# A change to a kernel

A Trainium2 kernel in raw Bass. Each change is traced through the code before it is run; then its result is given, and at the end why.

## The inputs

From the reference program:

~~~python
D_MODEL = 1024
BATCH = 1
SEQ = 1024
DEPTH = 2
GRID_W = 64
CTX_LEN = 256
NORM_EPS = 1e-6
ROPE_BASE = 10000.0
Q_BLOCK = 128
MLA_HEADS = 6
MLA_Q_RANK = 256
MLA_KV_RANK = 128
MLA_NOPE = 64
MLA_ROPE = 32
MLA_V = 64
MLA_WIDTH = MLA_HEADS * MLA_V
MLA_SCALE = (MLA_NOPE + MLA_ROPE) ** -0.5
SWA_HEADS = 6
SWA_KV_HEADS = 2
SWA_REP = SWA_HEADS // SWA_KV_HEADS
SWA_HEAD_DIM = 64
SWA_WINDOW = 128
SWA_WIDTH = SWA_HEADS * SWA_HEAD_DIM
SWA_SCALE = SWA_HEAD_DIM ** -0.5
CONV_CH = 256
CONV_K = 3
MIX_WIDTH = MLA_WIDTH + SWA_WIDTH + CONV_CH
IN_SPLITS = (MLA_Q_RANK, MLA_KV_RANK, MLA_ROPE, SWA_WIDTH, SWA_KV_HEADS * SWA_HEAD_DIM, SWA_KV_HEADS * SWA_HEAD_DIM, CONV_CH, CONV_CH, CONV_CH)
IN_WIDTH = sum(IN_SPLITS)
N_EXPERTS = 16
EXPERT_FF = 512
EC_CAPACITY_FACTOR = 2
N_MOD = 6
DEPTH_2 = 1
CHUNK = 64
PLE_DIM = 256
ROPE_THETA = 10000.0
GLA_HEADS = 4
GLA_WIDTH = D_MODEL // 2
GLA_DK = GLA_WIDTH // 2 // GLA_HEADS
GLA_DV = GLA_WIDTH // GLA_HEADS
GLA_GATE_RANK = 16
def setup_inputs(seed=0):
    out = dict(first_inputs(seed))
    for name, value in second_inputs(seed + 1).items():
        if name != "x":
            out[name + "_2"] = value
    return out
def setup_inputs(seed=0):
    import zlib
    import numpy as np
    out = dict(_drawn_inputs(seed))
    spreads = {}
    factors = {'norm1_g': 4.116,
     'mla_q_norm_g': 8.0,
     'mla_kv_norm_g': 8.0,
     'swa_sink': 8.0,
     'norm2_g': 4.761,
     'b_a_2': 2.957,
     'lam_q2_2': 8.0,
     'lam_k2_2': 8.0,
     'norm_ple_2': 3.056}
    for name, (base, spread) in spreads.items():
        noise = np.random.default_rng([zlib.crc32(name.encode()), seed]).standard_normal(out[name].shape)
        drawn = base * np.exp(spread * noise) if base else spread * noise
        out[name] = __import__('jax').numpy.asarray(drawn.astype(out[name].dtype))
    for name, factor in factors.items():
        out[name] = (out[name] * factor).astype(out[name].dtype)
    return out
~~~

## The kernel

This version passes the check below. Parts that the changes do not touch are left out, as marked.

~~~python
from contextlib import ExitStack, contextmanager
import math
import numpy as np
import concourse.bass as bass
from concourse import mybir
F32 = mybir.dt.float32
F32R = mybir.dt.float32r
BF16 = mybir.dt.bfloat16
U32 = mybir.dt.uint32
I32 = mybir.dt.int32
ALU = mybir.AluOpType
ACT = mybir.ActivationFunctionType
AX = mybir.AxisListType
P = 128
D = 1024
KD = D // P
# ... lines 17 to 22 left out
NE, FF = 16, 512
CAP_L, CAP_C = 2 * NLAT // NE, 2 * NCTX // NE
SLOTS = CAP_L + CAP_C
# ... lines 26 to 33 left out
HT0 = XT0 + KD * NTS
# ... lines 35 to 38 left out
SEL0 = ARENA - 160
def sl(i, n=1):
    return bass.ds(i, n)
# ... lines 42 to 45 left out
        self.eng, self.sem, self.n, self.base = eng, sem, 0, 0
# ... lines 47 to 55 left out
        self.rows = dram("rows", NT, D)
        self.shares = dram("shares", EARLY_SHARES, P, NLAT)
        self.moe = [dram(f"moe{l}", NT, D) for l in range(LAYERS)]
        self.arena_at, self.tensors = (nc.sbuf_base + 31) // 32 * 32, {}
        ctx.enter_context(nc.sbuf_tensor("arena", [P, ARENA], F32))
        self.psum = ctx.enter_context(nc.psum_tensor("psum", [P, 8 * 512], F32))
        self.bank = [self.psum[:, 512 * b:512 * (b + 1)] for b in range(8)]
        self.pools = [[ctx.enter_context(nc.semaphore(f"stage{k}_{i}")) for i in range(48)] for k in range(2)]
        self.swdge = [[ctx.enter_context(nc.semaphore(f"rows{l}_{i}")) for i in range(11)] for l in range(LAYERS)]
# ... lines 65 to 67 left out
        self.ident = const("ident", [P, P])
# ... lines 69 to 84 left out
        for r0, r1 in ((XT0, HT0), (HT0, PR0), (PR0, ARENA)):
# ... lines 86 to 104 left out
    def part(self, off, *shape):
        return self.at(off, *shape, dt=F32R)
    def keep_busy(self, pe, n, bank=7):
        for _ in range(n):
            pe.matmul(self.bank[bank][:, 0:3 * P], self.bmask[:, 2 * P:3 * P], self.bmask[:, 0:3 * P],
                      start=True, stop=True, skip_group_check=True)
    @contextmanager
    def stage(self):
        nc = self.nc
        mine, before = self.pools[self.turn % 2], self.pools[(self.turn + 1) % 2]
        left = list(mine)
        with nc.Block(no_gpsimd_drain=True) as block:
            if self.turn:
                @block.gpsimd
                def _(pool):
                    pool.sem_clear(range(before[0].num, before[-1].num + 1))
            yield block, (lambda n=1: left.pop(0) if n == 1 else [left.pop(0) for _ in range(n)])
        self.turn += 1
# ... lines 123 to 129 left out
    ring = k.at(wring, 2, KT * wide)
# ... lines 131 to 137 left out
        def _(sp):
            if before:
                before(sp, pre)
            def body(i, first, js=(0, 1)):
                for j in js:
                    if not first:
                        sp.wait_ge(full[j * C + C - 1], i)
                    sp.dma_start(ring[:, j, :], w_tile(2 * i + j)).then_inc(loaded[j], 16)
            halves(sp, M, body)
# ... lines 147 to 179 left out
            def _(act):
                drain(act, "act")
        if "dve" in engines:
            @block.vector
            def _(dve):
                drain(dve, "dve")
# ... lines 186 to 191 left out
def pick(T, m, t0, n, rows=slice(0, P)):
# ... lines 193 to 195 left out
def tile_of(W, m):
    if isinstance(m, int):
        return W[m]
    return W[sl(m)].rearrange("a p n -> p (a n)")
class Modulation:
    GROUPS, G = 12, 4
    def __init__(self, k, l, sem, ring, rows, banks, columns, groups, slots=4):
        self.k, self.l, self.range, self.slots = k, l, groups, slots
        self.ring, self.rows = k.at(ring, slots, KD * 512), k.at(rows, 2, 512)
        self.banks, self.columns = banks, columns
        self.loaded, self.made, self.taken, self.turned, self.own = sem(slots), sem(), sem(), sem(), sem()
# ... lines 207 to 214 left out
        for kt in range(KD):
# ... lines 216 to 237 left out
        at = l * 6 * KD
# ... lines 239 to 249 left out
        self.m, self.first, self.n = m, first, len(m.range)
# ... lines 251 to 271 left out
        def _(sp):
            sp.dma_start(x[:, :], a["cond"]).then_inc(ld2, 16)
            sp.dma_start(k.ident[:, :], a["ident"]).then_inc(ld, 16)
            sp.dma_start(k.vec[:, :], a["vec"]).then_inc(ld, 16)
            sp.dma_start(k.bmask[:, :], a["band_mask"]).then_inc(ld, 16)
            for g in range(6):
                m.load_one(sp, g)
            sp.dma_start(k.at(XN0, KD, NT), a["x"]).then_inc(xin, 16)
            sp.wait_ge(xin, 16)
        @block.tensor
        def _(pe):
            pe.wait_ge(cond_set, 2)
            pe.wait_ge(ld, 48)
            for g in range(6):
                m.multiply_one(pe, g)
                if g:
                    m.turn_one(pe, g - 1)
            m.turn_one(pe, 5)
        @block.scalar
        def _(act):
            act.wait_ge(ld2, 16)
            act.activation(e[:, :], x[:, :], ACT.Exp, scale=-1.0).then_inc(ex, 1)
            for g in range(6):
                m.take_one(act, g)
# ... lines 296 to 319 left out
    def __init__(self, k, sem, src, dst, KT, chunks, gain, shift, at_, width=D, each=False, parts=None,
                 parked=None, banks=range(8)):
        self.k, self.src, self.dst, self.gain, self.shift, self.width = k, src, dst, gain, shift, width
# ... lines 323 to 332 left out
        sq, rs, src, dst, work, upto = self.sq, self.rs, self.src, self.dst, self.work, self.upto
# ... lines 334 to 353 left out
        for c, (t0, n, kts) in enumerate(work):
# ... lines 355 to 360 left out
        for c, (t0, n, kts) in enumerate(self.work if self.parts else []):
# ... lines 362 to 381 left out
        k, rs, src, dst = self.k, self.rs, self.src, self.dst
        link = Links(dve, self.own)
        for c, (t0, n, kts) in enumerate(self.work):
# ... lines 385 to 408 left out
        self.src, self.KT, self.chunks, self.parts = src, KT, chunks, parts
# ... lines 410 to 432 left out
def norm(k, src, dst, KT, chunks, gain, shift, at_=FREE0, width=D, each=False):
# ... lines 434 to 440 left out
    def __init__(self, k, sem, src, chunks, gain, parts, ring, r, banks, first=None, width=D, slots=8, place=lambda c, kt: KD * c + kt + 1):
        self.RING, self.place = slots, place
        self.k, self.src, self.chunks, self.gain, self.parts, self.width = k, src, chunks, gain, parts, width
        self.sq, self.r, self.banks = k.at(ring, self.RING, 512), r, banks
        self.first = first
# ... lines 446 to 449 left out
        for kt in kts:
# ... lines 451 to 453 left out
        for kt in kts:
# ... lines 455 to 485 left out
        bank = lambda w: self.k.bank[self.banks[self.sums_of * c + w]][:, 0:n]
# ... lines 487 to 513 left out
    raw, lo, hi = k.at(wring, 2, D), k.part(wring, 2, D), k.part(whi, 2, D)
    with k.stage() as (block, sem):
        loaded, full, free = sem(2), sem(4), sem(4)
        w_hi, w_lo, sent = sem(), sem(), sem()
        S = scaled(sem)
# ... lines 519 to 521 left out
        def _(sp):
            for n in range(M):
                if n >= 2:
                    sp.wait_ge(full[2 * (n % 2) + 1], n // 2)
                sp.dma_start(raw[:, n % 2, :], w_tile(n)).then_inc(loaded[n % 2], 16)
                if sync_work:
                    sync_work(sp, n, S, sent)
# ... lines 529 to 553 left out
        def _(pool):
            S.pool(pool)
# ... lines 556 to 611 left out
    raw, lo = k.at(wring, 2, W), k.part(wring, 2, W)
    hi = k.part(wring + 2 * W if whi is None else whi, 2, W)
    with k.stage() as (block, sem):
        loaded, full, free = sem(2), sem(2 * C), sem(2 * C)
        w_hi, w_lo, pre = sem(), sem(), sem()
# ... lines 617 to 622 left out
        def _(sp):
            for n in range(M):
                j = n % 2
                if n >= 2:
                    sp.wait_ge(full[j * C + C - 1], n // 2)
                sp.dma_start(raw[:, j, :], w_tile(n)).then_inc(loaded[j], 16)
                if n == 1:
                    if before:
                        before(sp, pre)
                if extra and n:
                    extra.sync(sp, n)
# ... lines 634 to 672 left out
        def _(act):
            def split(n):
                act.wait_ge(loaded[n % 2], 16 * (n // 2) + 16)
                if n >= 2:
                    act.wait_ge(full[n % 2 * C + C - 1], n // 2)
                act.activation(hi[:, n % 2, :], raw[:, n % 2, :], ACT.Copy).then_inc(w_hi, 1)
            drain(act, "act", split)
        @block.vector
        def _(dve):
            def split(n):
                dve.wait_ge(w_hi, n + 1)
                dve.tensor_tensor(lo[:, n % 2, :], raw[:, n % 2, :], hi[:, n % 2, :].bitcast(F32), ALU.subtract).then_inc(w_lo, 1)
            drain(dve, "dve", split)
            if extra:
                extra.m.finish(dve)
# ... lines 688 to 698 left out
    turned = [SK, SQ, SQ + 1, SQ + 2]
# ... lines 700 to 702 left out
        ld, swapped, used, tfull, own, z, y = [sem() for _ in range(7)]
        @block.sync
        def _(sp):
            for dst, src in ((cos, "swa_cos"), (sin, "swa_sin"), (mcos, "mla_cos"), (msin, "mla_sin"), (swap, "swap32")):
                sp.dma_start(dst, k.a[src]).then_inc(ld, 16)
# ... lines 708 to 720 left out
        def _(act):
            for g in range(3):
                act.wait_ge(tfull, g + 1)
                n = min(4, NT // P - 4 * g)
                act.activation(SV[:, 8 * g:8 * g + 2 * n, 0:64], k.bank[g][:, 0:n * P].rearrange("p (a b) -> p a b", b=64), ACT.Copy)
        @block.gpsimd
        def _(pool):
            pool.memset(SV[:, :, 64:P], 1.0)
            for f in range(2):
                t0 = seq[0][0]
                pool.tensor_tensor(PR[:, CC + f, t0:NT], PR[:, CC + f, t0:NT], PR[:, CU + f, t0:NT], ALU.mult).then_inc(z, 1)
            for f in range(2):
                pool.wait_ge(y, f + 1)
                t0 = seq[0][0]
                pool.tensor_tensor(MIX[:, 6 + f, t0:NT], PR[:, CU + f, t0:NT], PR[:, CB + f, t0:NT], ALU.mult)
# ... lines 736 to 787 left out
    half = lambda g: slice(64 * g, 64 * g + 64)
    sums = lambda n: k.bank[6 + n % 2][:, 0:H * WIDE].rearrange("p (h c) -> p h c", c=WIDE)
    with k.stage() as (block, sem):
        k_hi, k_lo, q_hi, q_lo, s_full, nb_set, p_set, sk_set, own = [sem() for _ in range(9)]
        t_full, pt_a, pt_b, pv_done, args_set, o_out, blank, backed, placed = [sem() for _ in range(9)]
# ... lines 793 to 823 left out
            def turned(u):
                pe.wait_ge(p_set, u + 1)
                if u:
                    pe.wait_ge(pt_a, u)
                    pe.wait_ge(pt_b, second(u)) if second(u) else None
                for t in range(tiles(u)):
                    mm = pe.transpose(k.bank[4 + t // 4][:, (t % 4) * P:(t % 4 + 1) * P], pr[:, u % 2, t * P:(t + 1) * P], k.ident[:, :])
                    if t == min(4, tiles(u)) - 1 or t == 4:
                        mm.then_inc(t_full, 1)
# ... lines 833 to 864 left out
        def _(pool):
            for g in range(2):
                pool.memset(klo[half(1 - g), g, :].bitcast(F32), 0.0).then_inc(blank, 1)
# ... lines 868 to 989 left out
        k_in, q_in, v_in, tab_in, full, turned, ones_set, ready = [sem() for _ in range(8)]
        out = {"act": sem(), "dve": sem()}
        @block.sync
        def _(sp):
            sp.dma_start(wk, k.a["w_uk"][l].rearrange("m p n -> p m n")).then_inc(k_in, 16)
            sp.dma_start(wq, k.a["w_uq"][l].rearrange("m p (k n) -> p m k n", k=2)).then_inc(q_in, 16)
            sp.dma_start(table, k.a["kr_table"]).then_inc(tab_in, 16)
            sp.dma_start(wv, k.a["w_uv"][l]).then_inc(v_in, 16)
# ... lines 998 to 1054 left out
        def _(pool):
            pool.memset(V[:, :, 64:P], 1.0).then_inc(ones_set, 1)
            pool.wait_ge(ones_set, 1)
            for y, x in enumerate(rotated):
                kind, m, t0, n = items[x]
                pool.wait_ge(turned, y + 1)
                pool.wait_ge(out["dve"], upto("dve", x))
                pool.tensor_tensor(QT[64:96, m, t0:t0 + n], QT[64:96, m, t0:t0 + n], tmp[64:96, y % 3, :], ALU.add).then_inc(ready, 1)
def latent_attention(k, l, with_ctx):
    QT, KT, V, MIX = k.at(XT0, 6, NT), k.at(KT0, 6, NT), k.at(V0, NT // P * 6, P), k.at(HT0, KD, NT)
    H, R, LAG, ROW = 6, 4, 2, MLA_ROW
# ... lines 1066 to 1085 left out
    S_BANK, C_BANK, O_BANK, M_BANK = (0, 1, 2), (3, 4), (5, 6), 7
# ... lines 1087 to 1094 left out
        lo, hi, last = upto[mine[0]], upto[mine[-1] + 1], units[u][3] - 2
        cut = lambda x: lo + min(hi - lo, -(-(hi - lo) * min(x, last) // last))
# ... lines 1097 to 1102 left out
        c_full, p_set, d_done, rec_set, o_out, own = [sem() for _ in range(6)]
# ... lines 1104 to 1262 left out
def residual(k, M, KT, chunks, w_tile, rhs, gate, before=None, wring=FREE0, make=None, put=None, beside=None):
# ... lines 1264 to 1274 left out
def token_parts(k, hi, lo, stride=NT, t1=0):
# ... lines 1276 to 1288 left out
def project_in(k, l, with_ctx):
    X, PR, MIX = k.at(XN0, KD, NT), k.at(PR0, 15, NT), k.at(HT0, KD, NT)
# ... lines 1291 to 1306 left out
    M = len(order)
# ... lines 1308 to 1311 left out
    first = 0 if with_ctx else NCTX
    q_parts = [(0, NCTX), (NCTX, 512), (NCTX + 512, 512)] if with_ctx else [(NCTX, 512), (NCTX + 512, 512)]
    at = {m: n for n, m in enumerate(order)}
    KV_SUMS, TURN, Q_SUMS = 3, 5, 6
    last = 3 * ((M - 1) % 2) + 2
    acc = k.moe[l] if with_ctx else k.moe[l][NCTX:NT, :]
    shifts = k.mods[:, l * 6 * KD:l * 6 * KD + KD, :]
    with k.stage() as (block, sem):
        loaded, full, free, w_hi, w_lo = sem(2), sem(6), sem(6), sem(), sem()
# ... lines 1321 to 1323 left out
        turned, own_sv, z, y = sem(), sem(), sem(), sem()
        zeroed, cleared = k.swdge[l][6], sem()
        S = Scaled(k, sem, lambda kt, t0, n: X[:, kt, t0:t0 + n], ALL, gain, parts, PR0, r, (6, 7, 6), slots=16,
                   place=lambda c, kt: 2 * kt + c + 1 if c < 2 else 2 * KD + kt + 1)
# ... lines 1328 to 1596 left out
    with_ctx = l < LAYERS - 1
# ... lines 1598 to 1603 left out
def selected(k):
    s = k.at(SEL0, 8, NE)
    return s[:, 0, :].bitcast(U32), s[:, 1, :].bitcast(U32), s[:, 2, :], s[:, 3, :]
def route(k, l, with_ctx):
# ... lines 1608 to 1617 left out
    rows = [k.at(p, D) for p in (o + wide_o + 4 * D, o + wide_o + 5 * D, o + 3600)]
# ... lines 1619 to 1621 left out
    rl, rc, al, ac = selected(k)
# ... lines 1623 to 1629 left out
    SUM, AFF, BACK, LISTS = 3, 2, 2, (4, 5, 3)
# ... lines 1631 to 1637 left out
    with k.stage() as (block, sem):
# ... lines 1639 to 1641 left out
        sub, ex, aff, afft, top, back, own, late, turned = [sem() for _ in range(9)]
# ... lines 1643 to 1660 left out
                    sp.dma_start(to[:, 0:4096], tile_of(k.a["w_gate"], l * NE + j)).then_inc(w_gu, 16)
                    sp.dma_start(to[:, 4096:8192], tile_of(k.a["w_up"], l * NE + j)).then_inc(w_gu, 16)
                    sp.dma_start(to[:, 8192:12288], tile_of(k.a["w_down"], l * NE + j)).then_inc(w_d, 16)
# ... lines 1664 to 1841 left out
        def _(pool):
            for m, t in enumerate(tiles):
                w = 1 if t < CT else 0
                if m == 0:
                    pool.wait_ge(sh_out, 2 * len(sets))
                pool.wait_ge(row_out, 2 * m + 2)
                pool.tensor_tensor(rows[m % 3], rows[m % 3], SH[:, w, :], ALU.add).then_inc(added, 1)
        @block.vector
        def _(dve):
# ... lines 1851 to 1872 left out
            sums = k.bank[SUM][:, 32 * t_first:32 * NT // P].rearrange("p (t e) -> p t e", e=32)
            dve.tensor_scalar(r.rearrange("p (t a) -> p t a", a=1), sums[:, :, NE:NE + 1], 1.0 / D, EPS, ALU.mult, ALU.add).then_inc(meaned, 1)
# ... lines 1875 to 1883 left out
            dve.tensor_tensor(s, s, wide(st[:, 0, 0:n]), ALU.subtract).then_inc(sub, 1)
# ... lines 1885 to 1893 left out
            for c0 in range(0, CAP_L, 8):
# ... lines 1895 to 1897 left out
                link(dve.max_index(idx[rows_, c0:c0 + 8].bitcast(U32), v8, w))
                if c0 + 8 < CAP_L:
                    link(dve.match_replace(w, v8, w, -1.0))
            if with_ctx:
                link(dve.tensor_copy(idxf[ctx_rows, 0:CAP_C], idx[ctx_rows, 0:CAP_C].bitcast(U32)))
            dve.tensor_copy(idxf[0:32 + NE, :], idx[0:32 + NE, :].bitcast(U32)).then_inc(top, 1)
            dve.wait_ge(turned, 1)
            front, back_, b0 = k.bank[LISTS[0]], k.bank[LISTS[1]], k.bank[BACK]
            dve.tensor_copy(later, back_[:, 0:2 * NE]).then_inc(late, 1)
            if with_ctx:
                dve.tensor_copy(rc[0:CAP_C, :], k.bank[LISTS[2]][0:CAP_C, 0:NE])
                dve.tensor_copy(ac[0:CAP_C, :], k.bank[LISTS[2]][0:CAP_C, NE:2 * NE])
            dve.wait_ge(back, 1)
            link(dve.tensor_copy(al, b0[:, NE:2 * NE]))
            link(dve.tensor_scalar(best[:, 0, :], b0[:, 0:NE], float(W2), None, ALU.add))
            link(dve.tensor_tensor(best[:, 1, :], front[:, NE:2 * NE], al, ALU.is_ge))
            link(dve.tensor_tensor(al, front[:, NE:2 * NE], al, ALU.max))
            link(dve.tensor_tensor(best[:, 2, :], front[:, 0:NE], best[:, 0, :], ALU.subtract))
            link(dve.tensor_tensor(best[:, 2, :], best[:, 2, :], best[:, 1, :], ALU.mult))
            link(dve.tensor_tensor(best[:, 2, :], best[:, 2, :], best[:, 0, :], ALU.add))
# ... lines 1918 to 1924 stand in the diff
    side = (0, 1) if with_ctx else (1, 0)
    xg, xc = k.at(o, 2, D), k.at(o + 2 * D, 2, D)
    xgT = k.at(o + 4 * D, 2, KD, SLOTS)
    hid = k.at(o + 4 * D + 2 * KD * SLOTS, 2, 4, SLOTS)
    o2 = o + 4 * D + 2 * KD * SLOTS + 8 * SLOTS
    sg, ys, yc = k.at(o2, 2, SLOTS), k.at(o2 + 2 * SLOTS, 2, D), k.at(o2 + 2 * SLOTS + 2 * D, 2, D)
    aslot = k.at(SEL0 + 5 * NE, 2)
    slots = k.at(SEL0 + 4 * NE, 6)
    rl, rc, al, ac = selected(k)
    N2 = NE // 2
    per = 512 // W
    groups = [(g, min(per, KD - g)) for g in range(0, KD, per)]
    GA, GV = [g for g in range(len(groups)) if g % 2 == 0], [g for g in range(len(groups)) if g % 2]
    acc = k.moe[l]
    YF = 3 if with_ctx else 2
    yt = k.at(o2 + 2 * SLOTS + 4 * D, D)
    assert o2 + 2 * SLOTS + 5 * D <= SEL0
    assert o2 + 2 * SLOTS + 6 * D <= SEL0
    thirds = not with_ctx
    raw_hid, hid_hi, hid_lo = k.at(o + 2 * D, 2, SLOTS), k.part(o + 2 * D + 2 * SLOTS, 4, SLOTS), k.part(o + 2 * D + 6 * SLOTS, 4, SLOTS)
    down_hi, down_lo = k.part(o2 + 2 * SLOTS + 2 * D, 4 * D), k.part(HT0, 2, 12 * 1024)[:, :, 8192:12288]
    pieces = [slice(2 * D * m, 2 * D * m + 2 * D) for m in range(2)]
    lslot = [slots[:, j:j + 1].bitcast(U32) for j in range(2)]
    cslot = [slots[0:CAP_C, 2 + j:3 + j].bitcast(U32) for j in range(2)]
    lout, cout = slots[:, 4:5].bitcast(U32), slots[0:CAP_C, 5:6].bitcast(U32)
    def pairs(eng, body):
        body(0, True, False)
        with eng.Fori(1, N2 - 1) as i:
            body(i, False, False)
        body(N2 - 1, False, True)
    with k.stage() as (block, sem):
        idx_set, out_idx, aff_set, gate_set = [sem() for _ in range(4)]
        w_gu, w_d = k.swdge[l][7:9], k.swdge[l][9:11]
        gate = k.at(SEL0 + 5 * NE + 4, 9)
        g0, g1, gc0, gc1, s_done, sc_done = k.swdge[l][:6]
        g_in, gc_in = (g0, g1), (gc0, gc1)
        t_full, x_act, x_dve, gu_full, silu, hid_in, y_full, y_act, y_dve, yt_set = [sem() for _ in range(10)]
        gated, h_hi, d_hi, d_lo = [sem() for _ in range(4)]
        @block.sync
        def _(sp):
            def body(i, first, last):
                for j in range(2):
# ... lines 1967 to 1971 left out
                    sp.dma_start(ring[:, side[j], 0:4096], tile_of(k.a["w_gate"], l * NE + e)).then_inc(w_gu[j], 16)
                    sp.dma_start(ring[:, side[j], 4096:8192], tile_of(k.a["w_up"], l * NE + e)).then_inc(w_gu[j], 16)
                    if not first:
                        sp.wait_ge(y_full, YF * (e - 1))
                    sp.dma_start(ring[:, side[j], 8192:12288], tile_of(k.a["w_down"], l * NE + e)).then_inc(w_d[j], 16)
            pairs(sp, body)
        @block.gpsimd
        def _(pool):
            def hold(pool):
                held[0] = held[0] % 8 + 1
                pool.tensor_tensor(gate[:, held[0]:held[0] + 1], gate[:, 0:1], gate[:, 0:1], ALU.mult)
            held = [0]
            pool.memset(gate, 0.0).then_inc(gate_set, 1)
            pool.wait_ge(gate_set, 1)
            def gather(e, j, steady):
# ... lines 1987 to 2000 left out
            def body(i, first, last):
                for j in range(2):
# ... lines 2003 to 2012 left out
                    pool.indirect_dma_start(acc, bass.IndirectOffsetOnAxis(ap=lout, axis=0), ys[:, j, :], None,
                                            compute_op=ALU.add).then_inc(s_done, 16)
                    if with_ctx:
# ... lines 2016 to 2022 left out
                        pool.indirect_dma_start(acc, bass.IndirectOffsetOnAxis(ap=cout, axis=0), yc[0:CAP_C, j, :], None,
                                                compute_op=ALU.add).then_inc(sc_done, 16)
# ... lines 2025 to 2029 left out
        def _(pe):
# ... lines 2031 to 2053 left out
            def body(i, first, last):
                for j in range(2):
# ... lines 2056 to 2074 left out
                    def down(bank, c0, c1, half):
                        for kt in range(4):
                            w0 = 8192 + kt * D + half * 512
                            if thirds:
                                w, to = slice(kt * D + half * 512, kt * D + half * 512 + 512), k.bank[bank][0:CAP_L, :]
# ... lines 2080 to 2086 left out
                    old = not (first and j == 0)
                    if with_ctx:
                        if old:
                            pe.wait_ge(y_dve, 2 * e)
                        for kt in range(4):
                            for half in range(2):
                                w0, r0 = 8192 + kt * D + half * 512, 64 * half + 32 * (kt % 2)
# ... lines 2094 to 2108 left out
        def _(act):
# ... lines 2110 to 2113 left out
            def body(i, first, last):
                for j in range(2):
# ... lines 2116 to 2133 left out
                    act.activation(aslot[:, j:j + 1], al[:, sl(e)], ACT.Copy).then_inc(aff_set, 1)
                    act.wait_ge(aff_set, e + 1)
                    if not first:
                        act.wait_ge(s_done, 16 * (e - 1))
                    for h in range(2):
                        act.wait_ge(y_full, YF * e + h + (2 if with_ctx else 1))
                        act.activation(ys[:, j, 512 * h:512 * h + 512], k.bank[5 + h][:, :], ACT.Copy,
                                       scale=aslot[:, j:j + 1]).then_inc(y_act, 1)
            pairs(act, body)
        @block.vector
        def _(dve):
            def low_part(e, m):
                dve.wait_ge(h_hi, 4 * e + m + 1)
                dve.tensor_tensor(hid_lo[:, m, 0:W], raw_hid[:, m % 2, 0:W], hid_hi[:, m, 0:W].bitcast(F32), ALU.subtract).then_inc(hid_in, 1)
            take_x(dve, 0, 0, GV, x_dve)
            def body(i, first, last):
                for j in range(2):
                    e = 2 * i + j
                    for m in range(4):
                        dve.wait_ge(silu, 4 * e + m + 1)
# ... lines 2154 to 2159 left out
                        dve.tensor_tensor(raw_hid[:, m % 2, 0:W], sg[:, m % 2, 0:W], k.bank[m % 2][:, W:2 * W],
                                          ALU.mult).then_inc(gated, 1)
                        if m:
                            low_part(e, m - 1)
                        if m in (1, 2):
                            dve.wait_ge(d_hi, 2 * e + m)
                            w = pieces[m - 1]
                            dve.tensor_tensor(down_lo[:, side[j], w], ring[:, side[j], 8192:12288][:, w], down_hi[:, w].bitcast(F32), ALU.subtract).then_inc(d_lo, 1)
                    if thirds:
                        low_part(e, 3)
                    if not (last and j == 1):
                        take_x(dve, e + 1, 1 - j, GV, x_dve)
                    if with_ctx:
                        if not first:
                            dve.wait_ge(sc_done, 16 * (e - 1))
                        dve.wait_ge(y_full, YF * e + 1)
                        for h in range(2):
                            cut, t = slice(512 * h, 512 * h + 512), yt[0:CAP_C, 512 * h:512 * h + 512]
                            dve.tensor_copy(t, k.bank[7][64 * h + 32:64 * h + 64, :]).then_inc(yt_set, 1)
                            dve.wait_ge(yt_set, 4 * e + 2 * h + 1)
                            dve.tensor_tensor(t, k.bank[7][64 * h:64 * h + 32, :], t, ALU.add).then_inc(yt_set, 1)
# ... lines 2181 to 2186 stand in the diff
    R = 8
    rows = k.at(PR0, R, D)
    tiles = list(range(0 if with_ctx else CT, TT))
    srcv = k.moe[l].rearrange("(t p) n -> t p n", p=P)
    with k.stage() as (block, sem):
        loaded, full, free = sem(R), sem(), sem()
        @block.sync
        def _(sp):
            for i, t in enumerate(tiles):
                if i >= R:
                    sp.wait_ge(full, 2 * (i - R) + 2)
                sp.dma_start(rows[:, i % R, :], srcv[t]).then_inc(loaded[i % R], 16)
        @block.tensor
        def _(pe):
            k.keep_busy(pe, 9)
            for i in range(len(tiles)):
                pe.wait_ge(loaded[i % R], 16 * (i // R) + 16)
                for q in range(2):
# ... lines 2205 to 2207 left out
                    for f in range(4):
                        c0 = (4 * q + f) * P
                        mm = pe.transpose(k.bank[n % 8][:, f * P:(f + 1) * P], rows[:, i % R, c0:c0 + P], k.ident[:, :])
# ... lines 2211 to 2213 left out
            k.keep_busy(pe, 38, n % 8)
        @block.vector
        def _(dve):
            for i, t in enumerate(tiles):
                tok = t * P
                for q in range(2):
                    n = 2 * i + q
                    dve.wait_ge(full, n + 1)
                    for f in range(4):
                        m = 4 * q + f
                        to = XN[:, m, tok:tok + P] if with_ctx else XM[:, m, tok - NCTX:tok - NCTX + P]
                        ins = dve.scalar_tensor_tensor(to, k.bank[n % 8][:, f * P:(f + 1) * P], mod(k, l, 5, m, tok), XT[:, m, tok:tok + P],
                                                       ALU.mult, ALU.add)
                    ins.then_inc(free, 1)
def second_half(k, l, gain):
# ... lines 2229 to 2235 stand in the diff
LT = NLAT // P
DH, DSCALE = 4, 64 ** -0.5
LAM_INIT = 0.8 - 0.6 * math.exp(0.0)
FFT = 22
GQ, GK, GA, GG, DQ, DK, GV, DV = 0, 2, 4, 5, 9, 13, 17, 21
NPROJ = 25
END2 = PR0 + NPROJ * NLAT
XM0 = PR0 + 17 * NLAT
XF0 = PR0 + 14 * NLAT
def latent(v):
    return v[:, :, NCTX:NT]
def halves_of(k, hi, lo):
    h, l = k.part(hi, KD, NLAT), k.part(lo, KD, NLAT)
# ... lines 2249 to 2252 left out
def project2(k):
    X, PR = k.at(XM0, KD, NLAT), k.at(PR0, NPROJ, NLAT)
    col = lambda name, kt: k.vec[:, k.v[name] + kt:k.v[name] + kt + 1]
    both = k.gain[:, 0:KD, 0]
# ... lines 2257 to 2271 left out
    with k.stage() as (block, sem):
        @block.vector
        def _(dve):
            dve.tensor_tensor(both, k.vec[:, k.v["final_g"]:k.v["final_g"] + KD], k.vec[:, k.v["norm_mix"]:k.v["norm_mix"] + KD], ALU.mult)
# ... lines 2276 to 2280 left out
    def evict(dve, n, c, bank, S, free, sent):
# ... lines 2282 to 2284 left out
        if order[n] == GG and c == 0:
            dve.wait_ge(made["turned"], 8)
# ... lines 2287 to 2317 left out
            dve.tensor_tensor(x, x, tmp, ALU.add).then_inc(made["turned"], 1)
# ... lines 2319 to 2336 left out
        for kt in RES.get(n, ()):
# ... lines 2338 to 2383 left out
def linear_attention(k):
    PR, MIX = k.at(PR0, NPROJ, NLAT), k.at(HT0, KD, NT)
# ... lines 2386 to 2388 left out
    S, gate = k.at(PR0 + GV * NLAT, 2, NCH, P), PR[:, GG:GG + GH, :]
# ... lines 2390 to 2395 left out
    last = lambda f: k.blast[:, f * NCH:(f + 1) * NCH].rearrange("p (m a) -> p m a", a=1)
# ... lines 2397 to 2401 left out
        sq, meaned, rooted, scaled, turned, put = [sem() for _ in range(6)]
        @block.sync
        def _(sp):
            sp.dma_start(keepf, k.a["fwd_keep"]).then_inc(ld, 16)
            sp.dma_start(keepb, k.a["bwd_keep"]).then_inc(ld, 16)
# ... lines 2407 to 2531 left out
        def _(pool):
            pool.memset(aT, 0.0).then_inc(zer, 1)
            for f in range(2):
                pool.wait_ge(qbs, f + 1)
                pool.tensor_tensor(kb[:, f, :], kb[:, f, :], kk[:, f, :], ALU.mult).then_inc(kbs, 1)
            for h in range(GH):
                pool.tensor_scalar(gate[:, h, :], gate[:, h, :], k.vec[:, k.v["gla_norm"] + h:k.v["gla_norm"] + h + 1], None,
                                   ALU.mult).then_inc(grown, 1)
# ... lines 2540 to 2630 left out
def differential_attention(k):
    PR, MIX = k.at(PR0, NPROJ, NLAT), k.at(HT0, KD, NT)
# ... lines 2633 to 2654 left out
        def _(sp):
            sp.dma_start(cmask, k.a["chunk_mask"]).then_inc(ld, 16)
# ... lines 2657 to 2786 left out
        def _(pool):
            def scale(h):
                pool.wait_ge(r_set, h + 1)
                for i in range(LT):
                    pool.tensor_scalar(O[:, h % 2, i, :], O[:, h % 2, i, :], rr[:, h, i:i + 1], None, ALU.mult).then_inc(even, 1)
            for h in range(DH):
                scale(h)
# ... lines 2794 to 2867 left out
def feed_up(k):
    X, H = k.at(XF0, KD, NLAT), k.at(PR0, FFT, NLAT)
# ... lines 2870 to 2989 left out
        def _(pool):
            S.pool(pool)
            for n in range(1, KD - 1):
                pool.wait_ge(squared, n + 1)
                if n > 1:
                    pool.wait_ge(gathered, n - 1)
                pool.tensor_tensor(total, sq[:, 0, :] if n == 1 else total, sq[:, n % 2, :], ALU.add).then_inc(gathered, 1)
# ... lines 2997 to 3095 left out
def feed_down(k, load_residual):
    XT, H = k.at(XT0, KD, NT), k.at(PR0, FFT, NLAT)
# ... lines 3098 to 3107 left out
        def _(sp):
            for s in range(S):
                if s >= RAW:
                    sp.wait_ge(used, s - RAW + 1)
                sp.dma_start(raw[:, s % RAW, :], k.a["w_down_2"][s // FFT, s % FFT]).then_inc(loaded[s % RAW], 16)
                if s == RAW + 4:
                    load_residual(sp, pre)
        @block.scalar
        def _(act):
            for s in range(S):
                if s >= SPLIT:
                    act.wait_ge(used, s - SPLIT + 1)
                act.wait_ge(loaded[s % RAW], 16 * (s // RAW) + 16)
                act.activation(whi[:, s % SPLIT, :], raw[:, s % RAW, :], ACT.Copy).then_inc(w_hi, 1)
                act.activation(xhi[:, s % SPLIT, :], H[:, s % FFT, :], ACT.Copy).then_inc(x_hi, 1)
# ... lines 3123 to 3166 left out
def second_block(k):
    XT, HT, PR, MIX = k.at(XT0, KD, NT), k.at(HT0, KD, NT), k.at(PR0, NPROJ, NLAT), k.at(HT0, KD, NT)
# ... lines 3169 to 3310 left out
~~~

## The check

Each version is built for the chip and then run in the instruction-level simulator with its race detector on. The run must end, and the outputs must be finite and agree with the reference within bounds. A version can fail by a data race, a semaphore race, a deadlock, NaN or inf, wrong values, a read of memory that it has not written, or a refusal by the build. The simulator fills memory that was never written with NaN and refuses most reads of bytes that still belong to an earlier tile.

## Change 1, to the kernel above

~~~diff
--- before.py
+++ after.py
@@ -1918,7 +1918,8 @@
             dve.tensor_scalar(rl, best[:, 2, :], float(NCTX), None, ALU.add)
             if m1:
                 m1.finish(dve)
-def experts(k, l, with_ctx):
+def experts(k, l):
+    with_ctx = False
     ring = k.at(HT0, 2, 12 * 1024)
     o = HT0 + 24 * 1024
     W = SLOTS if with_ctx else CAP_L
@@ -2181,6 +2182,307 @@
                             dve.wait_ge(yt_set, 4 * e + 2 * h + 2)
                             dve.tensor_scalar(yc[0:CAP_C, j, cut], t, ac[0:CAP_C, sl(e)], None, ALU.mult).then_inc(y_dve, 1)
             pairs(dve, body)
+def context_experts(k, l):
+    ring, low = k.at(HT0, 2, 12 * 1024), k.part(HT0, 2, 12 * 1024)
+    o = HT0 + 24 * 1024
+    xg, small = k.at(o, D), k.at(o + D, 2, D)
+    xc, yc = small[0:CAP_C, 0, :], small[0:CAP_C, 1, :]
+    sums = k.at(o + D, 4, 512)[64:64 + CAP_C, 0:2, :]
+    yt, hid_c = k.at(o + 3 * D, D)[0:CAP_C, :], k.at(o + 4 * D, 512)[0:CAP_C, :]
+    o1 = o + 4 * D + 512
+    xh, xl, xct = k.part(o1, KD, P), k.part(o1 + D, KD, P), k.at(o1 + 2 * D, KD, CAP_C)
+    o2 = o1 + 2 * D + KD * CAP_C
+    hid, hid_t, ys = k.at(o2, 512), k.at(o2 + 512, 4, SLOTS), k.at(o2 + 512 + 4 * SLOTS, 2, D)
+    high = k.part(o2 + 512 + 4 * SLOTS + 2 * D, 4, 2, FF)
+    assert o2 + 512 + 4 * SLOTS + 2 * D + 8 * FF <= SEL0
+    side = (0, 1)
+    aslot, slots = k.at(SEL0 + 5 * NE, 2), k.at(SEL0 + 4 * NE, 6)
+    rl, rc, al, ac = selected(k)
+    N2 = NE // 2
+    acc = k.moe[l]
+    lslot = [slots[:, j:j + 1].bitcast(U32) for j in range(2)]
+    cslot = [slots[0:CAP_C, 2 + j:3 + j].bitcast(U32) for j in range(2)]
+    lout, cout = slots[:, 4:5].bitcast(U32), slots[0:CAP_C, 5:6].bitcast(U32)
+    GU = 3
+    def raw_part(j, kt):
+        return ring[:, side[j], 0:8192].rearrange("p (u a) -> p u a", u=2)[:, :, kt * FF:(kt + 1) * FF]
+    def low_part(j, kt):
+        return low[:, side[j], 0:8192].rearrange("p (u a) -> p u a", u=2)[:, :, kt * FF:(kt + 1) * FF]
+    def pairs(eng, body):
+        body(0, True, False)
+        with eng.Fori(1, N2 - 1) as i:
+            body(i, False, False)
+        body(N2 - 1, False, True)
+    with k.stage() as (block, sem):
+        idx_set, out_idx, aff_set, gate_set = [sem() for _ in range(4)]
+        w_gu, w_d = k.swdge[l][7:9], k.swdge[l][9:11]
+        gate = k.at(SEL0 + 5 * NE + 4, 9)
+        g0, g1, gc0, gc1, s_done, sc_done = k.swdge[l][:6]
+        g_in, gc_in = (g0, g1), (gc0, gc1)
+        t_full, x_hi, x_lo, xc_out, w_hi, w_lo, used = [sem() for _ in range(7)]
+        c_full, c_out, c_sum, c_silu, c_gated, silu, gated = [sem() for _ in range(7)]
+        hc_full, hc_out, h_full, h_out = [sem() for _ in range(4)]
+        y_full, y_act, y_dve, yt_set = [sem() for _ in range(4)]
+        @block.sync
+        def _(sp):
+            def body(i, first, last):
+                for j in range(2):
+                    e = 2 * i + j
+                    if not first:
+                        sp.wait_ge(used, KD * (e - 1))
+                    sp.dma_start(ring[:, side[j], 0:4096], tile_of(k.a["w_gate"], l * NE + e)).then_inc(w_gu[j], 16)
+                    sp.dma_start(ring[:, side[j], 4096:8192], tile_of(k.a["w_up"], l * NE + e)).then_inc(w_gu[j], 16)
+                    if not first:
+                        sp.wait_ge(y_full, 3 * (e - 1))
+                    sp.dma_start(ring[:, side[j], 8192:12288], tile_of(k.a["w_down"], l * NE + e)).then_inc(w_d[j], 16)
+            pairs(sp, body)
+        @block.gpsimd
+        def _(pool):
+            def hold(pool):
+                held[0] = held[0] % 8 + 1
+                pool.tensor_tensor(gate[:, held[0]:held[0] + 1], gate[:, 0:1], gate[:, 0:1], ALU.mult)
+            held = [0]
+            pool.memset(gate, 0.0).then_inc(gate_set, 1)
+            pool.wait_ge(gate_set, 1)
+            def gather(e, j, steady):
+                if steady:
+                    pool.wait_ge(t_full, GU * e)
+                hold(pool)
+                pool.tensor_copy(lslot[j], rl[:, sl(e)]).then_inc(idx_set, 1)
+                pool.wait_ge(idx_set, 2 * e + 1)
+                hold(pool)
+                pool.indirect_dma_start(xg, None, k.rows, bass.IndirectOffsetOnAxis(ap=lslot[j], axis=0)).then_inc(g_in[j], 16)
+                hold(pool)
+                pool.tensor_copy(cslot[j], rc[0:CAP_C, sl(e)]).then_inc(idx_set, 1)
+                pool.wait_ge(idx_set, 2 * e + 2)
+                hold(pool)
+                pool.indirect_dma_start(xc, None, k.rows, bass.IndirectOffsetOnAxis(ap=cslot[j], axis=0)).then_inc(gc_in[j], 16)
+            gather(0, 0, False)
+            def body(i, first, last):
+                for j in range(2):
+                    e = 2 * i + j
+                    if not (last and j == 1):
+                        gather(e + 1, 1 - j, True)
+                    pool.wait_ge(y_act, 2 * (e + 1))
+                    if not (first and j == 0):
+                        pool.wait_ge(s_done, 16 * e)
+                    hold(pool)
+                    pool.tensor_copy(lout, rl[:, sl(e)]).then_inc(out_idx, 1)
+                    pool.wait_ge(out_idx, 2 * e + 1)
+                    hold(pool)
+                    pool.indirect_dma_start(acc, bass.IndirectOffsetOnAxis(ap=lout, axis=0), ys[:, j, :], None,
+                                            compute_op=ALU.add).then_inc(s_done, 16)
+                    pool.wait_ge(y_dve, 2 * (e + 1))
+                    if not (first and j == 0):
+                        pool.wait_ge(sc_done, 16 * e)
+                    hold(pool)
+                    pool.tensor_copy(cout, rc[0:CAP_C, sl(e)]).then_inc(out_idx, 1)
+                    pool.wait_ge(out_idx, 2 * e + 2)
+                    hold(pool)
+                    pool.indirect_dma_start(acc, bass.IndirectOffsetOnAxis(ap=cout, axis=0), yc, None,
+                                            compute_op=ALU.add).then_inc(sc_done, 16)
+            pairs(pool, body)
+            pool.wait_ge(s_done, 16 * NE)
+            pool.wait_ge(sc_done, 16 * NE)
+        @block.tensor
+        def _(pe):
+            k.keep_busy(pe, 70)
+            def turn_context(i, j):
+                pe.wait_ge(gc_in[j], 16 * i + 16)
+                for kt in range(KD):
+                    mm = pe.transpose(k.bank[4][:, kt * CAP_C:(kt + 1) * CAP_C], xc[:, kt * P:(kt + 1) * P], k.ident[0:CAP_C, 0:CAP_C])
+                mm.then_inc(t_full, 1)
+            def turn_latent(i, j):
+                pe.wait_ge(g_in[j], 16 * i + 16)
+                for g in range(2):
+                    for f in range(4):
+                        kt = 4 * g + f
+                        mm = pe.transpose(k.bank[2 + g][:, f * P:(f + 1) * P], xg[:, kt * P:(kt + 1) * P], k.ident[:, :])
+                    mm.then_inc(t_full, 1)
+            def latent(j, kt):
+                for u in range(2):
+                    to, hi, lo = k.bank[u][:, :], high[:, kt % 4, u, :], low_part(j, kt)[:, u, :]
+                    pe.matmul(to, xh[:, kt, :], hi, start=(kt == 0), stop=False)
+                    pe.matmul(to, xh[:, kt, :], lo, start=False, stop=False)
+                    mm = pe.matmul(to, xl[:, kt, :], hi, start=False, stop=(kt == KD - 1))
+                mm.then_inc(used, 1)
+            def context(e, i, j):
+                pe.wait_ge(xc_out, e + 1)
+                pe.wait_ge(w_gu[j], 32 * i + 32)
+                for kt in range(0, KD, 2):
+                    for u in range(2):
+                        for x in range(2):
+                            r0, w0 = 64 * u + 32 * x, 4096 * u + (kt + x) * FF
+                            mm = pe.matmul(k.bank[7][r0:r0 + CAP_C, :], xct[:, kt + x, :], ring[:, side[j], w0:w0 + FF],
+                                           start=(kt == 0), stop=(kt == KD - 2), skip_group_check=True)
+                mm.then_inc(c_full, 1)
+            turn_context(0, 0)
+            turn_latent(0, 0)
+            context(0, 0, 0)
+            def body(i, first, last):
+                for j in range(2):
+                    e = 2 * i + j
+                    old, more = not (first and j == 0), not (last and j == 1)
+                    pe.wait_ge(x_lo, 2 * (e + 1))
+                    if old:
+                        pe.wait_ge(yt_set, 4 * e)
+                    for kt in range(KD):
+                        pe.wait_ge(w_lo, KD * e + kt + 1)
+                        latent(j, kt)
+                    if more:
+                        turn_context(i + j, 1 - j)
+                    pe.wait_ge(c_gated, e + 1)
+                    for kt in range(4):
+                        mm = pe.transpose(k.bank[4][:, 256 + kt * CAP_C:256 + (kt + 1) * CAP_C], hid_c[:, kt * P:(kt + 1) * P],
+                                          k.ident[0:CAP_C, 0:CAP_C])
+                    mm.then_inc(hc_full, 1)
+                    if more:
+                        turn_latent(i + j, 1 - j)
+                    pe.wait_ge(gated, e + 1)
+                    for kt in range(4):
+                        mm = pe.transpose(k.bank[0][:, kt * P:(kt + 1) * P], hid[:, kt * P:(kt + 1) * P], k.ident[:, :])
+                    mm.then_inc(h_full, 1)
+                    if more:
+                        context(e + 1, i + j, 1 - j)
+                    pe.wait_ge(w_d[j], 16 * i + 16)
+                    pe.wait_ge(hc_out, e + 1)
+                    for kt in range(4):
+                        for half in range(2):
+                            w0, r0 = 8192 + kt * D + half * 512, 64 * half + 32 * (kt % 2)
+                            mm = pe.matmul(k.bank[1][r0:r0 + CAP_C, :], hid_t[:, kt, CAP_L:SLOTS], ring[:, side[j], w0:w0 + 512],
+                                           start=(kt < 2), stop=(kt >= 2), skip_group_check=True)
+                    mm.then_inc(y_full, 1)
+                    pe.wait_ge(h_out, e + 1)
+                    if old:
+                        pe.wait_ge(y_act, 2 * e)
+                    for half in range(2):
+                        for kt in range(4):
+                            w0 = 8192 + kt * D + half * 512
+                            mm = pe.matmul(k.bank[5 + half][:, :], hid_t[:, kt, 0:CAP_L], ring[:, side[j], w0:w0 + 512],
+                                           start=(kt == 0), stop=(kt == 3))
+                        mm.then_inc(y_full, 1)
+            pairs(pe, body)
+            k.keep_busy(pe, 52, 0)
+        def turned(g):
+            return k.bank[2 + g][:, :].rearrange("p (a b) -> p a b", b=P), slice(4 * g, 4 * g + 4)
+        @block.scalar
+        def _(act):
+            def x_high(e, g):
+                act.wait_ge(t_full, GU * e + g + 2)
+                src, kts = turned(g)
+                act.activation(xh[:, kts, :], src, ACT.Copy).then_inc(x_hi, 1)
+            def w_high(e, i, j, kt, steady):
+                if kt == 0:
+                    act.wait_ge(w_gu[j], 32 * i + 32)
+                if steady:
+                    act.wait_ge(used, KD * e + kt - 3)
+                act.activation(high[:, kt % 4, :, :], raw_part(j, kt), ACT.Copy).then_inc(w_hi, 1)
+            def context_out(e):
+                act.wait_ge(c_full, e + 1)
+                for u in range(2):
+                    act.activation(sums[:, u, :], k.bank[7][64 * u + 32:64 * u + 64, :], ACT.Copy).then_inc(c_out, 1)
+            def context_silu(e):
+                act.wait_ge(c_sum, 2 * e + 1)
+                act.activation(sums[:, 0, :], sums[:, 0, :], ACT.Silu).then_inc(c_silu, 1)
+            for g in range(2):
+                x_high(0, g)
+            for kt in range(4):
+                w_high(0, 0, 0, kt, False)
+            context_out(0)
+            context_silu(0)
+            def body(i, first, last):
+                for j in range(2):
+                    e = 2 * i + j
+                    more = not (last and j == 1)
+                    for kt in range(4, KD):
+                        w_high(e, i, j, kt, True)
+                    act.wait_ge(used, KD * (e + 1))
+                    act.activation(hid, k.bank[0][:, :], ACT.Silu).then_inc(silu, 1)
+                    if more:
+                        for g in range(2):
+                            x_high(e + 1, g)
+                    act.wait_ge(h_full, e + 1)
+                    act.activation(hid_t[:, :, 0:CAP_L], k.bank[0][:, :].rearrange("p (a b) -> p a b", b=P), ACT.Copy).then_inc(h_out, 1)
+                    if more:
+                        for kt in range(4):
+                            w_high(e + 1, i + j, 1 - j, kt, True)
+                        context_out(e + 1)
+                        context_silu(e + 1)
+                    act.activation(aslot[:, j:j + 1], al[:, sl(e)], ACT.Copy).then_inc(aff_set, 1)
+                    act.wait_ge(aff_set, e + 1)
+                    if not first:
+                        act.wait_ge(s_done, 16 * (e - 1))
+                    for h in range(2):
+                        act.wait_ge(y_full, 3 * e + h + 2)
+                        act.activation(ys[:, j, 512 * h:512 * h + 512], k.bank[5 + h][:, :], ACT.Copy,
+                                       scale=aslot[:, j:j + 1]).then_inc(y_act, 1)
+            pairs(act, body)
+        @block.vector
+        def _(dve):
+            def context_in(e):
+                dve.wait_ge(t_full, GU * e + 1)
+                dve.tensor_copy(xct, k.bank[4][:, 0:KD * CAP_C].rearrange("p (a b) -> p a b", b=CAP_C)).then_inc(xc_out, 1)
+            def x_low(e, g):
+                dve.wait_ge(x_hi, 2 * e + g + 1)
+                src, kts = turned(g)
+                dve.tensor_tensor(xl[:, kts, :], src, xh[:, kts, :].bitcast(F32), ALU.subtract).then_inc(x_lo, 1)
+            def w_low(e, j, kt):
+                if kt == 0:
+                    dve.wait_ge(c_full, e + 1)
+                dve.wait_ge(w_hi, KD * e + kt + 1)
+                dve.tensor_tensor(low_part(j, kt), raw_part(j, kt), high[:, kt % 4, :, :].bitcast(F32), ALU.subtract).then_inc(w_lo, 1)
+            def context_sums(e):
+                for u in range(2):
+                    dve.wait_ge(c_out, 2 * e + u + 1)
+                    dve.tensor_tensor(sums[:, u, :], k.bank[7][64 * u:64 * u + 32, :], sums[:, u, :], ALU.add).then_inc(c_sum, 1)
+            def context_gated(e):
+                dve.wait_ge(c_sum, 2 * e + 2)
+                dve.wait_ge(c_silu, e + 1)
+                dve.tensor_tensor(hid_c, sums[:, 0, :], sums[:, 1, :], ALU.mult).then_inc(c_gated, 1)
+            context_in(0)
+            for g in range(2):
+                x_low(0, g)
+            for kt in range(4):
+                w_low(0, 0, kt)
+            context_sums(0)
+            context_gated(0)
+            def body(i, first, last):
+                for j in range(2):
+                    e = 2 * i + j
+                    more = not (last and j == 1)
+                    for kt in range(4, KD):
+                        w_low(e, j, kt)
+                    if more:
+                        context_in(e + 1)
+                    dve.wait_ge(silu, e + 1)
+                    dve.tensor_tensor(hid, hid, k.bank[1][:, :], ALU.mult).then_inc(gated, 1)
+                    dve.wait_ge(hc_full, e + 1)
+                    dve.tensor_copy(hid_t[:, :, CAP_L:SLOTS],
+                                    k.bank[4][:, 256:384].rearrange("p (a b) -> p a b", b=CAP_C)).then_inc(hc_out, 1)
+                    if more:
+                        for g in range(2):
+                            x_low(e + 1, g)
+                        for kt in range(2):
+                            w_low(e + 1, 1 - j, kt)
+                        context_sums(e + 1)
+                    dve.wait_ge(y_full, 3 * e + 1)
+                    for h in range(2):
+                        dve.tensor_copy(yt[:, 512 * h:512 * h + 512], k.bank[1][64 * h + 32:64 * h + 64, :]).then_inc(yt_set, 1)
+                    for h in range(2):
+                        t = yt[:, 512 * h:512 * h + 512]
+                        dve.wait_ge(yt_set, 4 * e + h + 1)
+                        dve.tensor_tensor(t, k.bank[1][64 * h:64 * h + 32, :], t, ALU.add).then_inc(yt_set, 1)
+                    if more:
+                        for kt in range(2, 4):
+                            w_low(e + 1, 1 - j, kt)
+                        context_gated(e + 1)
+                    if not (first and j == 0):
+                        dve.wait_ge(sc_done, 16 * e)
+                    for h in range(2):
+                        cut = slice(512 * h, 512 * h + 512)
+                        dve.wait_ge(yt_set, 4 * e + 3 + h)
+                        dve.tensor_scalar(yc[:, cut], yt[:, cut], ac[0:CAP_C, sl(e)], None, ALU.mult).then_inc(y_dve, 1)
+            pairs(dve, body)
 def combine(k, l, with_ctx):
     XT = k.at(XT0, KD, NT)
     XM, XN = k.at(XM0, KD, NLAT), k.at(XN0, KD, NT)
@@ -2229,7 +2531,10 @@
     with_ctx = l < LAYERS - 1
     XT, HT = k.at(XT0, KD, NT), k.at(HT0, KD, NT)
     route(k, l, with_ctx)
-    experts(k, l, with_ctx)
+    if with_ctx:
+        context_experts(k, l)
+    else:
+        experts(k, l)
     combine(k, l, with_ctx)
 GH, GC = 4, 64
 NCH = NLAT // GC
~~~

### Trace

1. The diff, hunk by hunk.
- `experts(k, l)` fixes `with_ctx = False`; its body is otherwise kept.
- New `context_experts`: ring at `HT0`, split buffers after `o`, PSUM banks 0 to 7, 26 stage semaphores, and `k.swdge[l][0:11]`.
- `second_half` selects between the two by `with_ctx`.

2. Space. D=1024, KD=8, CAP_L=128, CAP_C=32, SLOTS=160. `o1 = o+4608` and `o2 = o+6912`; the end is `o2+512+640+2048+4096 = o+14208`. The removed context form asserted `o2 + 2 * SLOTS + 6 * D <= SEL0`, which is o+7936+320+6144 = o+14400. The new layout is smaller. `sums` shares columns with `xc` but sits on partitions 64:96, while `xc` and `yc` are on 0:32. The stage has 26 semaphores from a pool of 48.

3. Do the weight loads replace bytes still in use? Expert e waits `used, KD * (e - 1)`. For e=2 that is 8, all of expert 0; for e=15 it is 112, experts 0 to 13. `used` sits after the third product for each kt, and those products wait on `w_lo`, which itself waits on `w_hi`. Raw readers, the in-place low write and the PE reads are therefore all covered. `w_down` waits `y_full, 3 * (e - 1)`, also the whole of e-2.

4. Could the first expert loads already have been made in `route`? The route lines `.then_inc(w_gu, 16)` show a preload, but the lines choosing when and where it happens are left out. So are five lines of the old sync body. The new body always loads experts 0 and 1. If a preload ran with context, counts would be doubled; the printed lines do not settle that, so it carries no finding.

5. In-place low halves. `low_part` overwrites raw gate and up weights that `context` reads. `w_low` at kt=0 waits `c_full, e + 1`, set by the last context matmul. `high` has four slots: kt=4 waits `used` 8e+1, the use of kt=0; the next expert's kt=0 waits 8(e+1)-3 = 8e+5, the use of kt=4. Both counts fit.

6. Gather indices. For e+1 the call passes `i + j, 1 - j`: e=0 gives pair 0 slot 1, e=1 gives pair 1 slot 0, e=14 gives pair 7 slot 1. `gather(e+1)` waits `t_full` 3(e+1), so every transpose of expert e has read `xg` and `xc`. The scatters each wait for the previous one on their own semaphore, and `yc` waits `sc_done, 16 * e`. `ys` has two slots and waits 16(e-1).

7. Legality. `hid_c` takes two inputs, both on partitions 64:96, so they share a start quadrant. `context_sums` and the `yt` additions take one PSUM operand and one SBUF operand. Pool never names PSUM. `xh`, `xl`, `high` and `low` are written through F32R views before the matmuls read them. The three products hi·hi, hi·lo and lo·hi cover the intended latent sum.

8. Context sums. Bank 7 rows `64*u+32*x` hold gate or up, by even or odd kt; start falls on kt 0 and 1, stop on 6 and 7. ACT copies quadrant 1 and then 3, while DVE adds quadrant 0 and then 2. ACT on quadrant 3 may run beside DVE on quadrant 0, but the Trainium skill's PSUM page says different quadrants of one bank may be accessed together. Bank 7 is rewritten after `c_gated, e + 1`, behind both sums.

9. Waits around a middle expert, e=5. DVE: low parts 4 to 7, `context_in(6)`, `silu` 6, `hc_full` 6, then x and weight parts of expert 6. ACT: high parts 4 to 7, `used` 48, Silu, `x_high(6)`, `h_full` 6, high parts 0 to 3, context copy and Silu. PE: latent, context turn 6, hidden context turn, latent turn 6, hidden turn, context 6, down. `context_in(6)` needs only the turn already issued; PE's wait on `gated` needs DVE's product, which comes before any DVE wait on `context(6)`. ACT's `c_sum` 13 comes from `context_sums(6)`, ahead of DVE's `y_full` 16. No cycle appears. The last expert drops every `more` part, and nothing waits on those.

10. Banks 0, 1, 2, 3, 5 and 6. Bank 0: Silu reads, then `silu`, `gated`, the transposes, the ACT copy, `h_out`, and the next latent start. Bank 1: the DVE product precedes `gated`; context down follows it, and the next expert waits `yt_set, 4 * e`. Banks 2 and 3 are rewritten for e+1 after `x_lo, 2 * (e + 1)`. Banks 5 and 6 wait `y_act, 2 * e`. Each bank has its readers closed before the next PE write.

11. Bank 4 is used twice: columns 0:256 for `xct` and 256:384 for `hid_c`. In body 0, PE runs `turn_context(0, 1)`, and its last transpose raises `t_full` to 4. DVE's `context_in(1)` waits exactly that, then runs `dve.tensor_copy(xct, k.bank[4][:, 0:KD * CAP_C]...)`. What holds PE back meanwhile? Its next lines are `pe.wait_ge(c_gated, e + 1)` and four transposes into `k.bank[4][:, 256 + ...]`.

12. For e=0, `c_gated` 1 comes from `context_gated(0)`, issued by DVE before the loop; PE's last latent kt needs `w_lo` 8, later on the same DVE stream. The wait is normally already met by then. For e=5, `context_gated(5)` closes body 4 before low parts 4 to 7, giving the same result. PE never waits on `xc_out` between the two groups; its first wait for that value is in `context(e + 1)`, after the `hid_c` transposes.

13. So PE writes columns 256:384 of bank 4 while DVE reads columns 0:256 of the same bank, on all four quadrants. The PSUM page says that a TensorE write and a VectorE read on one bank and quadrant at once collide even at disjoint columns, and that the guard must be by bank and quadrant. The bytes are disjoint, so a detector working only by bytes would see nothing. The bank conflict itself is real in bodies 0 to 14.

14. The reverse directions on bank 4 are closed. `turn_context(e+1)` follows the `xc_out, e + 1` wait and the previous body's `hc_out` wait. The hidden transposes of e likewise follow the previous `hc_out`.

15. Weighing: counts, space, slots and deadlock order hold. The one certain unordered pair is `context_in(e + 1)` against the `hid_c` transposes in bank 4, met first at expert 0. The unseen preload condition is a lesser risk. The forecast is a PSUM bank conflict, reported as a data race, with a remaining chance that only byte overlap is tested.

Verdict before the run: it fails with a data race (chance of passing: 40 in 100).

### Result

The version failed with a data race.

~~~text
PsumBankConflict: PSUM bank conflict (core 0): DVE READ(psum) and the earlier PE WRITE(psum) both use PSUM bank 4, partitions 0-31, and nothing orders them: the earlier instruction is PE instruction #4126 and engine DVE is only synchronized with PE instructions through #4122.
Prior Instruction I-9316 :  PE Matmult out=[dt.float32@psum_set+2400:[[4096, 128], [1, 32]]] in=[dt.float32@ident_set:[[128, 32], [1, 32]], dt.float32@words20544_2_66_set+18784:[[29456, 32], [1, 128]]] start_tensor_calc=True stop_tensor_calc=True is_transpose=True tile_size=(32, 128) tile_position=(0, 0)  update:S[stage1_18]++1
Current Instruction I-10437 : DVE TensorCopy wait:S[stage1_4]>=4 out=[dt.float32@words20544_2_66_set+20960:[[29456, 128], [1, 256]]] in=[dt.float32@psum_set+2048:[[4096, 128], [1, 256]]]  update:S[stage1_7]++1
~~~

## Trying a fix

Steps 11 to 13 found this. PE #4126 is the last `hid_c` transpose (offset 2400, `hc_full`); the DVE copy is `context_in(1)` (offset 2048, `t_full` 4), synchronized only through turn #4122. PE needs `xc_out` at e + 2 before those transposes.

~~~diff
--- before.py
+++ after.py
@@ -2332,4 +2332,5 @@
                     if more:
                         turn_context(i + j, 1 - j)
+                        pe.wait_ge(xc_out, e + 2)
                     pe.wait_ge(c_gated, e + 1)
                     for kt in range(4):
~~~

`context_in(e + 1)` raises `xc_out` to e + 2 after its read of bank 4, so the `hid_c` transposes now follow it. The copy needs only finished latent work and the context turn, so no cycle arises. The last expert skips the wait. Bank 4's reverse directions are already guarded. Remaining risks are a later hidden fault or the unseen preload condition in `route`; neither is shown by the printed lines. Chance of passing: 80 in 100.

The patched version passed the check.

The run confirms that ordering the `hid_c` transposes behind the DVE copy removes the conflict, and no further fault showed; the patched version was not run on a chip. The patch cures the fault. It gives up only the overlap of that copy with the hidden transposes and the latent turn behind them. `turn_latent`, which writes banks 2 and 3, could stand ahead of the new wait; no run tested that.

## Why change 1 failed

The deciding rule is the one on the Trainium skill's PSUM page, which the checker enforces: guard by bank and quadrant, not by address. Disjoint columns are no protection. Before the change these lines did not exist; `context_experts` brought both groups into bank 4, and the tensor lines of the old context path are left out.

A chip is exposed too (not run): the page measured TensorE-write with VectorE-read collisions at disjoint columns, giving error 1004 and mostly wrong read data when they overlap in time.

The trace in hindsight. The forecast was right, for the real cause.

Step 1 is false in "`k.swdge[l][0:11]`": the function takes `[:6]`, `[7:9]` and `[9:11]`, so index 6 is untouched. Step 6 is false in "the call passes `i + j, 1 - j`": the gather is `gather(e + 1, 1 - j, True)`; the quoted arguments go to the turns. Step 12 is false in "closes body 4": the `sc_done` wait and two `y_dve` operations follow.

Step 4 rested on left-out lines. The patched version keeps its unconditional loads of experts 0 and 1 and passed, so the preload doubt led to no fault in the check. The result settles step 13's doubt: the checker tests banks, not only bytes.

To carry over. When two groups of PE writes share one PSUM bank and quadrant, even at disjoint columns, check that an engine reading the first group also waits for the second, or that PE waits for that read before writing again. The same rule covers any two different engines among TensorE, VectorE and ScalarE on one bank and quadrant. Order by bank and quadrant, not by columns.
